# Start-up of the kernel: order and split of the activation load, and the first weight unit's split moved ahead of the input's split

A Trainium2 kernel in raw Bass, reviewed for correctness before it was run.

## The reference

~~~python
import math
import jax, jax.numpy as jnp
from jax import lax
import numpy as np
D_MODEL = 1024
BATCH = 1
SEQ = 256
DEPTH = 2
N_MIXERS = 2
N_META = 16
D_FF = 2816
CONV_WIDTH = 3
HEAD_DIM = 64
V_DIM = 2 * HEAD_DIM
N_HEADS = D_MODEL // (2 * HEAD_DIM)
ROT_DIM = HEAD_DIM // 4
ROPE_THETA = 500000.0
Q_BLOCK = 128
FRONT_PAD = Q_BLOCK - N_META
N_CONV_LAYERS = (DEPTH + N_MIXERS - 1) // N_MIXERS
N_ATTN_LAYERS = DEPTH // N_MIXERS
NORM_EPS = 1e-6
SUBLN_EPS = 1e-5
NEG_INF = -1e30
def rms_norm(t, g, eps=NORM_EPS):
    t32 = t.astype(jnp.float32)
    t32 = t32 * lax.rsqrt(jnp.mean(t32 * t32, axis=-1, keepdims=True) + eps)
    return t32.astype(t.dtype) * g.astype(t.dtype)
def swiglu(h, w_gu, w_down):
    g, u = jnp.split(h @ w_gu, 2, axis=-1)
    return (jax.nn.silu(g) * u) @ w_down
def short_conv_mixer(h, w_in, conv_w, w_out):
    b, c, xt = jnp.split(h @ w_in, 3, axis=-1)
    u = c * xt
    u = lax.conv_general_dilated(
        u, conv_w[:, None, :].astype(u.dtype),
        window_strides=(1,), padding=((CONV_WIDTH - 1, 0),),
        dimension_numbers=('NWC', 'WIO', 'NWC'),
        feature_group_count=u.shape[-1])
    return (b * u) @ w_out
def partial_rope(t, cos, sin):
    half = ROT_DIM // 2
    t1 = t[..., :half]
    t2 = t[..., half:ROT_DIM]
    c = cos[None, :, None, None, :]
    s = sin[None, :, None, None, :]
    return jnp.concatenate([t1 * c - t2 * s, t1 * s + t2 * c, t[..., ROT_DIM:]], axis=-1)
def diff_attention_mixer(h, w_qkv, lam_p, subln_g, w_o, lambda_init):
    bsz, seq_len, d = h.shape
    dt = h.dtype
    q, k, v = jnp.split(h @ w_qkv, 3, axis=-1)
    q = q.reshape(bsz, seq_len, N_HEADS, 2, HEAD_DIM)
    k = k.reshape(bsz, seq_len, N_HEADS, 2, HEAD_DIM)
    v = v.reshape(bsz, seq_len, N_HEADS, V_DIM)
    pos = jnp.arange(seq_len, dtype=jnp.float32)
    inv_freq = ROPE_THETA ** (-jnp.arange(0, ROT_DIM, 2, dtype=jnp.float32) / ROT_DIM)
    ang = pos[:, None] * inv_freq[None, :]
    cos = jnp.cos(ang).astype(dt)
    sin = jnp.sin(ang).astype(dt)
    q = partial_rope(q, cos, sin)
    k = partial_rope(k, cos, sin)
    q = jnp.pad(q, ((0, 0), (FRONT_PAD, 0), (0, 0), (0, 0), (0, 0))).transpose(0, 2, 3, 1, 4)
    k = jnp.pad(k, ((0, 0), (FRONT_PAD, 0), (0, 0), (0, 0), (0, 0))).transpose(0, 2, 3, 1, 4)
    v = jnp.pad(v, ((0, 0), (FRONT_PAD, 0), (0, 0), (0, 0))).transpose(0, 2, 1, 3)
    lp = seq_len + FRONT_PAD
    lam32 = lam_p.astype(jnp.float32)
    lam = (jnp.exp(jnp.sum(lam32[0] * lam32[1])) - jnp.exp(jnp.sum(lam32[2] * lam32[3]))
           + lambda_init)
    scale = HEAD_DIM ** -0.5
    outs = []
    for j in range(lp // Q_BLOCK):
        q0, q1 = j * Q_BLOCK, (j + 1) * Q_BLOCK
        qb = q[:, :, :, q0:q1]
        kb = k[:, :, :, :q1]
        vb = v[:, :, :q1]
        s = jnp.einsum('bhcqd,bhckd->bhcqk', qb, kb).astype(jnp.float32) * scale
        qi = jnp.arange(q0, q1)[:, None]
        ki = jnp.arange(q1)[None, :]
        mask = (ki <= qi) & (ki >= FRONT_PAD)
        p = jax.nn.softmax(jnp.where(mask, s, NEG_INF), axis=-1)
        a = p[:, :, 0] - lam * p[:, :, 1]
        outs.append(jnp.einsum('bhqk,bhkv->bhqv', a.astype(dt), vb))
    o = jnp.concatenate(outs, axis=2)[:, :, FRONT_PAD:]
    o = rms_norm(o, subln_g, SUBLN_EPS) * (1.0 - lambda_init)
    o = o.transpose(0, 2, 1, 3).reshape(bsz, seq_len, d)
    return o @ w_o
def first_inputs(seed: int = 0) -> dict:
    key = jax.random.key(seed)
    ks = jax.random.split(key, 20)
    def nrm(k, shape, scale):
        return jax.random.normal(k, shape, jnp.float32) * scale
    def gains(k, shape):
        return 1.0 + nrm(k, shape, 0.02)
    D = D_MODEL
    return {
        'x': nrm(ks[0], (BATCH, SEQ, D), 1.0),
        'meta_tokens': nrm(ks[1], (N_META, D), 1.0),
        'ln_ffn1': gains(ks[2], (DEPTH, 2, D)),
        'ffn1_w_gu': nrm(ks[3], (DEPTH, D, 2 * D_FF), D ** -0.5),
        'ffn1_w_down': nrm(ks[4], (DEPTH, D_FF, D), D_FF ** -0.5),
        'ln_mix': gains(ks[5], (DEPTH, 2, D)),
        'conv_w_in': nrm(ks[6], (N_CONV_LAYERS, D, 3 * D), D ** -0.5),
        'conv_w': nrm(ks[7], (N_CONV_LAYERS, CONV_WIDTH, D), CONV_WIDTH ** -0.5),
        'conv_w_out': nrm(ks[8], (N_CONV_LAYERS, D, D), D ** -0.5),
        'attn_w_qkv': nrm(ks[9], (N_ATTN_LAYERS, D, 3 * D), D ** -0.5),
        'attn_lambda': nrm(ks[10], (N_ATTN_LAYERS, 4, HEAD_DIM), 0.1),
        'attn_subln_g': gains(ks[11], (N_ATTN_LAYERS, V_DIM)),
        'attn_w_o': nrm(ks[12], (N_ATTN_LAYERS, D, D), D ** -0.5),
        'ln_ffn2': gains(ks[13], (DEPTH, 2, D)),
        'ffn2_w_gu': nrm(ks[14], (DEPTH, D, 2 * D_FF), D ** -0.5),
        'ffn2_w_down': nrm(ks[15], (DEPTH, D_FF, D), D_FF ** -0.5),
    }
def first_block(x, meta_tokens, ln_ffn1, ffn1_w_gu, ffn1_w_down, ln_mix,
              conv_w_in, conv_w, conv_w_out, attn_w_qkv, attn_lambda,
              attn_subln_g, attn_w_o, ln_ffn2, ffn2_w_gu, ffn2_w_down):
    bsz = x.shape[0]
    meta = jnp.broadcast_to(meta_tokens.astype(x.dtype)[None], (bsz, N_META, x.shape[-1]))
    h = jnp.concatenate([meta, x], axis=1)
    for i in range(DEPTH):
        f = swiglu(rms_norm(h, ln_ffn1[i, 0]), ffn1_w_gu[i], ffn1_w_down[i])
        h = h + 0.5 * rms_norm(f, ln_ffn1[i, 1])
        hn = rms_norm(h, ln_mix[i, 0])
        j = i // N_MIXERS
        if i % N_MIXERS == 0:
            m = short_conv_mixer(hn, conv_w_in[j], conv_w[j], conv_w_out[j])
        else:
            lambda_init = 0.8 - 0.6 * math.exp(-0.3 * i)
            m = diff_attention_mixer(hn, attn_w_qkv[j], attn_lambda[j],
                                     attn_subln_g[j], attn_w_o[j], lambda_init)
        h = h + rms_norm(m, ln_mix[i, 1])
        f = swiglu(rms_norm(h, ln_ffn2[i, 0]), ffn2_w_gu[i], ffn2_w_down[i])
        h = h + 0.5 * rms_norm(f, ln_ffn2[i, 1])
    return h[:, N_META:]
HGRN_HEADS = 4
HGRN_KEY = 128
HGRN_VAL = 128
HGRN_KW = HGRN_HEADS * HGRN_KEY
HGRN_VW = HGRN_HEADS * HGRN_VAL
HGRN_CHUNK = 64
POOL_WINDOWS = (2, 4, 8, 16)
POOL_GROUP = 128
POOL_WIDTH = POOL_GROUP * len(POOL_WINDOWS)
FOX_HEADS = 16
FOX_HEAD_DIM = 64
FOX_WIDTH = FOX_HEADS * FOX_HEAD_DIM
FOX_BLOCK = 128
EVEN_IN = 2 * HGRN_KW + 2 * HGRN_VW + 2 * POOL_WIDTH
EVEN_MIX = HGRN_VW + POOL_WIDTH
ODD_IN = 4 * FOX_WIDTH + FOX_HEADS
N_EVEN = (DEPTH + 1) // 2
N_ODD = DEPTH // 2
EPS = 1e-6
def rms_norm_2(x, g):
    xf = x.astype(jnp.float32)
    y = xf * lax.rsqrt(jnp.mean(xf * xf, axis=-1, keepdims=True) + EPS)
    return (y * g.astype(jnp.float32)).astype(x.dtype)
def hgrn2_chunked(q, k, v, logf):
    b_, s_, h_, kd = q.shape
    vd = v.shape[-1]
    nc = s_ // HGRN_CHUNK
    def to_chunks(t):
        return t.reshape(b_, nc, HGRN_CHUNK, h_, t.shape[-1]).transpose(1, 0, 3, 2, 4)
    causal = jnp.tril(jnp.ones((HGRN_CHUNK, HGRN_CHUNK), dtype=bool))
    def step(state, inp):
        qc, kc, vc, gc = inp
        cum = jnp.cumsum(gc, axis=2)
        diff = cum[:, :, :, None, :] - cum[:, :, None, :, :]
        decay = jnp.where(causal[:, :, None], jnp.exp(jnp.minimum(diff, 0.0)), 0.0)
        scores = jnp.einsum('bhtk,bhsk,bhtsk->bhts', qc, kc, decay)
        out = (jnp.einsum('bhts,bhsv->bhtv', scores, vc)
               + jnp.einsum('bhtk,bhkv->bhtv', qc * jnp.exp(cum), state))
        last = cum[:, :, -1:, :]
        state = (jnp.exp(last[:, :, 0, :])[..., None] * state
                 + jnp.einsum('bhsk,bhsv->bhkv', kc * jnp.exp(last - cum), vc))
        return state, out
    s0 = jnp.zeros((b_, h_, kd, vd), jnp.float32)
    _, out = lax.scan(step, s0, (to_chunks(q), to_chunks(k), to_chunks(v), to_chunks(logf)))
    return out.transpose(1, 0, 3, 2, 4).reshape(b_, s_, h_, vd)
def multiscale_pool(u):
    b_, s_, _ = u.shape
    groups = u.reshape(b_, s_, len(POOL_WINDOWS), POOL_GROUP)
    csum = jnp.cumsum(groups, axis=1)
    csum = jnp.concatenate([jnp.zeros_like(csum[:, :1]), csum], axis=1)
    pos = jnp.arange(s_)
    outs = []
    for gi, w in enumerate(POOL_WINDOWS):
        cg = csum[:, :, gi]
        lagged = jnp.concatenate([jnp.zeros((b_, w - 1, POOL_GROUP), cg.dtype), cg[:, :s_ - w + 1]], axis=1)
        count = jnp.minimum(pos + 1, w).astype(cg.dtype)[None, :, None]
        outs.append((cg[:, 1:] - lagged) / count - groups[:, :, gi])
    return jnp.stack(outs, axis=2)
def even_mixer(h, w_in, lower, onorm_g, pool_w, pool_scale, w_out):
    b_, s_, _ = h.shape
    proj = (h @ w_in).astype(jnp.float32)
    cuts = [HGRN_KW, 2 * HGRN_KW, 2 * HGRN_KW + HGRN_VW, 2 * HGRN_KW + 2 * HGRN_VW,
            2 * HGRN_KW + 2 * HGRN_VW + POOL_WIDTH]
    q, f, i, g_a, u, g_b = jnp.split(proj, cuts, axis=-1)
    lb = lower.astype(jnp.float32)
    forget = lb + (1.0 - lb) * jax.nn.sigmoid(f)
    logf = jnp.log(forget)
    key = 1.0 - forget
    kh = lambda t: t.reshape(b_, s_, HGRN_HEADS, HGRN_KEY)
    o_a = hgrn2_chunked(kh(q), kh(key), i.reshape(b_, s_, HGRN_HEADS, HGRN_VAL), kh(logf))
    o_a = rms_norm_2(o_a, onorm_g.reshape(HGRN_HEADS, HGRN_VAL)).reshape(b_, s_, HGRN_VW) * jax.nn.silu(g_a)
    pooled = multiscale_pool(u)
    o_b = jnp.einsum('bsgc,gcd->bsgd', pooled, pool_w.astype(jnp.float32)).reshape(b_, s_, POOL_WIDTH)
    o_b = o_b * pool_scale.astype(jnp.float32) * jax.nn.silu(g_b)
    mixed = jnp.concatenate([o_a, o_b], axis=-1).astype(h.dtype)
    return mixed @ w_out
def odd_mixer(h, w_in, b_f, qnorm_g, knorm_g, w_out):
    b_, s_, _ = h.shape
    proj = (h @ w_in).astype(jnp.float32)
    q, k, v, g, fl = jnp.split(proj, [FOX_WIDTH, 2 * FOX_WIDTH, 3 * FOX_WIDTH, 4 * FOX_WIDTH], axis=-1)
    hd = lambda t: t.reshape(b_, s_, FOX_HEADS, FOX_HEAD_DIM)
    q = rms_norm_2(hd(q), qnorm_g).transpose(0, 2, 1, 3)
    k = rms_norm_2(hd(k), knorm_g).transpose(0, 2, 1, 3)
    v = hd(v).transpose(0, 2, 1, 3)
    logf = jax.nn.log_sigmoid(fl + b_f.astype(jnp.float32))
    cumf = jnp.cumsum(logf, axis=1).transpose(0, 2, 1)
    scale = FOX_HEAD_DIM ** -0.5
    outs = []
    for blk in range(s_ // FOX_BLOCK):
        q0 = blk * FOX_BLOCK
        q1 = q0 + FOX_BLOCK
        logits = (jnp.einsum('bhqd,bhkd->bhqk', q[:, :, q0:q1], k[:, :, :q1]) * scale
                  + cumf[:, :, q0:q1, None] - cumf[:, :, None, :q1])
        mask = jnp.arange(q0, q1)[:, None] >= jnp.arange(q1)[None, :]
        probs = jax.nn.softmax(jnp.where(mask, logits, -jnp.inf), axis=-1)
        outs.append(jnp.einsum('bhqk,bhkd->bhqd', probs, v[:, :, :q1]))
    o = jnp.concatenate(outs, axis=2).transpose(0, 2, 1, 3).reshape(b_, s_, FOX_WIDTH)
    o = o * jax.nn.silu(g)
    return o.astype(h.dtype) @ w_out
def second_inputs(seed: int = 0) -> dict:
    key = jax.random.key(seed)
    ks = jax.random.split(key, 16)
    nrm = jax.random.normal
    f32 = jnp.float32
    return {
        'x': nrm(ks[0], (BATCH, SEQ, D_MODEL), f32),
        'c': nrm(ks[1], (BATCH, D_MODEL), f32),
        'norm_g': 1.0 + 0.05 * nrm(ks[2], (DEPTH, D_MODEL), f32),
        'ada_w': 0.5 * D_MODEL ** -0.5 * nrm(ks[3], (DEPTH, D_MODEL, 3 * D_MODEL), f32),
        'ada_b': 0.02 * nrm(ks[4], (DEPTH, 3 * D_MODEL), f32),
        'hgrn_lb': 0.1 * nrm(ks[5], (DEPTH + 1, HGRN_KW), f32),
        'even_w_in': D_MODEL ** -0.5 * nrm(ks[6], (N_EVEN, D_MODEL, EVEN_IN), f32),
        'hgrn_onorm_g': 1.0 + 0.05 * nrm(ks[7], (N_EVEN, HGRN_VW), f32),
        'pool_w': POOL_GROUP ** -0.5 * nrm(ks[8], (N_EVEN, len(POOL_WINDOWS), POOL_GROUP, POOL_GROUP), f32),
        'pool_scale': 1.0 + 0.05 * nrm(ks[9], (N_EVEN, POOL_WIDTH), f32),
        'even_w_out': EVEN_MIX ** -0.5 * nrm(ks[10], (N_EVEN, EVEN_MIX, D_MODEL), f32),
        'odd_w_in': D_MODEL ** -0.5 * nrm(ks[11], (N_ODD, D_MODEL, ODD_IN), f32),
        'fox_b_f': jax.random.uniform(ks[12], (N_ODD, FOX_HEADS), f32, 1.0, 4.0),
        'fox_qnorm_g': 1.0 + 0.05 * nrm(ks[13], (N_ODD, FOX_HEAD_DIM), f32),
        'fox_knorm_g': 1.0 + 0.05 * nrm(ks[14], (N_ODD, FOX_HEAD_DIM), f32),
        'odd_w_out': FOX_WIDTH ** -0.5 * nrm(ks[15], (N_ODD, FOX_WIDTH, D_MODEL), f32),
    }
def second_block(x, c, norm_g, ada_w, ada_b, hgrn_lb, even_w_in, hgrn_onorm_g, pool_w, pool_scale,
              even_w_out, odd_w_in, fox_b_f, fox_qnorm_g, fox_knorm_g, odd_w_out):
    lower = jnp.cumsum(jax.nn.softmax(hgrn_lb.astype(jnp.float32), axis=0), axis=0)
    cond = jax.nn.silu(c)
    for l in range(DEPTH):
        mod = cond @ ada_w[l] + ada_b[l]
        shift, scale, gate = jnp.split(mod, 3, axis=-1)
        h = rms_norm_2(x, norm_g[l]) * (1.0 + scale[:, None, :]) + shift[:, None, :]
        j = l // 2
        if l % 2 == 0:
            y = even_mixer(h, even_w_in[j], lower[l], hgrn_onorm_g[j], pool_w[j], pool_scale[j], even_w_out[j])
        else:
            y = odd_mixer(h, odd_w_in[j], fox_b_f[j], fox_qnorm_g[j], fox_knorm_g[j], odd_w_out[j])
        x = x + gate[:, None, :] * y
    return x
def setup_inputs(seed=0):
    out = dict(first_inputs(seed))
    for name, value in second_inputs(seed + 1).items():
        if name != "x":
            out[name + "_2"] = value
    return out
def reference(
    x, meta_tokens, ln_ffn1, ffn1_w_gu, ffn1_w_down, ln_mix, conv_w_in, conv_w, conv_w_out,
    attn_w_qkv, attn_lambda, attn_subln_g, attn_w_o, ln_ffn2, ffn2_w_gu, ffn2_w_down, c_2,
    norm_g_2, ada_w_2, ada_b_2, hgrn_lb_2, even_w_in_2, hgrn_onorm_g_2, pool_w_2, pool_scale_2,
    even_w_out_2, odd_w_in_2, fox_b_f_2, fox_qnorm_g_2, fox_knorm_g_2, odd_w_out_2,
):
    x = first_block(
        x, meta_tokens, ln_ffn1, ffn1_w_gu, ffn1_w_down, ln_mix, conv_w_in, conv_w, conv_w_out,
        attn_w_qkv, attn_lambda, attn_subln_g, attn_w_o, ln_ffn2, ffn2_w_gu, ffn2_w_down,
    )
    return second_block(
        x, c_2, norm_g_2, ada_w_2, ada_b_2, hgrn_lb_2, even_w_in_2, hgrn_onorm_g_2, pool_w_2,
        pool_scale_2, even_w_out_2, odd_w_in_2, fox_b_f_2, fox_qnorm_g_2, fox_knorm_g_2,
        odd_w_out_2,
    )
_drawn_inputs = setup_inputs
def setup_inputs(seed=0):
    import zlib
    import numpy as np
    out = dict(_drawn_inputs(seed))
    spreads = {}
    factors = {'attn_subln_g': 4.893,
     'ln_ffn2': 3.231,
     'norm_g_2': 5.641,
     'ada_b_2': 5.787,
     'hgrn_lb_2': 8.0,
     'hgrn_onorm_g_2': 8.0,
     'pool_scale_2': 8.0,
     'fox_b_f_2': 4.202,
     'fox_qnorm_g_2': 8.0,
     'fox_knorm_g_2': 8.0}
    for name, (base, spread) in spreads.items():
        noise = np.random.default_rng([zlib.crc32(name.encode()), seed]).standard_normal(out[name].shape)
        drawn = base * np.exp(spread * noise) if base else spread * noise
        out[name] = __import__('jax').numpy.asarray(drawn.astype(out[name].dtype))
    for name, factor in factors.items():
        out[name] = (out[name] * factor).astype(out[name].dtype)
    return out
~~~

## The kernel before

This version passed the check below.

Parts that the change does not touch are left out, as marked.

~~~python
import numpy as np
import concourse.bass as bass
from concourse import mybir
from contextlib import ExitStack
F32 = mybir.dt.float32
F32R = mybir.dt.float32r
I32 = mybir.dt.int32
BF16 = mybir.dt.bfloat16
ALU = mybir.AluOpType
ACT = mybir.ActivationFunctionType
AX = mybir.AxisListType
P = 128
D = 1024
DC = D // P
META = 16
SEQ = 256
T = META + SEQ
FF = 2816
FC = FF // P
HALF = FC // 2
W8, W11 = DC * P, HALF * P
SLOTS = 4
HEADS = 8
LEVELS = 7
LAMBDA_INIT = 0.8 - 0.6 * float(np.exp(-0.3))
NEG = -1e30
STAGES = [("gu0", 11), ("dn0", 4), ("cin", 6), ("cout", 2), ("gu1", 11), ("dn1", 4),
          ("gu2", 11), ("dn2", 4), ("ain", 6), ("aout", 2), ("gu3", 11), ("dn3", 4),
          ("ein", 6), ("eout", 2), ("oin", 8), ("oout", 2)]
QUADS = dict(STAGES)
FIRST_QUAD = {}
# ... lines 32 to 35 left out
ALL_QUADS = _q
# ... lines 37 to 46 left out
REAL = ("aout", "resa", "pre3", "gu3", "dn3", "res3", "pree", "ein", "preo", "oin")
def toks(phase):
    return slice(META, T) if phase in REAL else slice(0, T)
def width(phase):
    return SEQ if phase in REAL else T
# ... lines 52 to 61 left out
N_PARAMS = _n
# ... lines 63 to 66 left out
N_CONSTS = _n
# ... lines 68 to 82 left out
def build(nc, w8, w11, ada_w, params_in, consts_in, masks_in, pool_w, bands_in, fl_w, x_in, out):
    ctx = ExitStack()
    with ctx:
        def sb(name, shape, dt=F32):
            return ctx.enter_context(nc.sbuf_tensor(name, shape, dt))
        def sem(name):
            return ctx.enter_context(nc.semaphore(name))
# ... lines 90 to 118 left out
        KA = P + META
        SCORE_AT = ((T, 0, KA), (0, KA, T))
# ... lines 121 to 151 left out
        HG_BANK = (0, 1, 2, 3, 6, 7, 0, 1, 2, 3, 6, 7, 2, 3, 6, 7)
        HG_PLACE = (4, 5, 6, 7, 0, 1, 2, 3, 12, 13, 14, 15, 20, 21, 22, 23)
        HG_CHUNKS = (4, 5, 6, 7, 0, 1, 2, 3)
        PAIRS, GATES = 8, 8
# ... lines 156 to 170 left out
        bank = [ctx.enter_context(nc.psum_tensor(f"bank{i}", [P, 512], F32)) for i in range(8)]
        STAT, ADA = bank[4], bank[5]
# ... lines 173 to 175 left out
        cum_in = sem("cum_in")
        params_in_, x_in_, tables_in = sem("params_in"), sem("x_in"), sem("tables_in")
        act_b, vec_b, pe_b = (Steps(sem(n)) for n in ("scalar_softmax_steps", "vector_softmax_steps", "tensor_softmax_steps"))
        act, vec, pe, pool = (Steps(sem(n)) for n in ("scalar_steps", "vector_steps", "tensor_steps", "gpsimd_steps"))
# ... lines 180 to 186 left out
        CH = [str(c) for c in range(DC)]
# ... lines 188 to 202 left out
        ENTER_ACT = (["hi0", "sq0", "hi1", "sq1"] + [f"{a}{c + e}" for c in (2, 4, 6) for a in ("hi", "sq") for e in (0, 1)])
        ENTER_VEC = ["t0", "h0", "t1", "lo0", "h1", "t2", "lo1", "h2", "t4", "lo2", "lo3", "h4", "t6", "lo4", "lo5", "h6",
                     "lo6", "lo7"]
        def together(c):
            return slice(c, c + 1) if c < 2 else slice(c, c + 2)
        def h_step(c):
            return f"h{c}" if c < 2 else f"h{c - c % 2}"
# ... lines 210 to 266 left out
        UNITS = SLOTS * QUADS["ain"]
        PERIODS = range(HEADS + 3)
# ... lines 269 to 338 left out
        HG_VEC = [f"{a}{h}" for h in range(4) for a in ("fg", "key", "fm")] + [f"q{h}" for h in range(4)] + ["dg0", "dg1"]
# ... lines 340 to 351 left out
        FOX_PERIODS = range(PAIRS + 3)
# ... lines 353 to 373 left out
                act.phase(f"fhi{p - 3}", ["hi"])
            if pair(p):
                act.phase(f"fq{p}", ["sq"])
                act.phase(f"c{u + 1}", ["c"])
            if pair(p - 2):
                act.phase(f"ft{p - 2}", ["t0", "t1"])
            if pair(p):
                act.phase(f"fk{p}", ["sq"])
                act.phase(f"c{u + 2}", ["c"])
            if pair(p - 1):
                act.phase(f"fv{p - 1}", ["vn"])
                act.phase(f"fe{p - 1}", ["e0A", "e0B", "e1A", "e1B"])
        for p in FOX_PERIODS:
            u = GATES + 3 * p
            if pair(p):
                vec.phase(f"d{u}", ["d"])
            if pair(p - 3):
                vec.phase(f"flo{p - 3}", ["lo"])
            if pair(p - 2):
                vec.phase(f"fs{p - 2}", ["r", "p0A", "p0B", "p1A", "p1B"])
            if pair(p - 1):
                vec.phase(f"fqk{p - 1}", ["q0", "q1", "k0", "k1"])
            if pair(p):
                vec.phase(f"d{u + 1}", ["d"])
                vec.phase(f"d{u + 2}", ["d"])
            if pair(p - 1):
                vec.phase(f"fm{p - 1}", ["m0A", "m0B", "m1A", "m1B", "n"])
            if pair(p - 2):
                vec.phase(f"ff{p - 2}", ["full"])
        pe.phase("fl", ["fl"])
        for p in FOX_PERIODS:
            if pair(p - 1):
                pe.phase(f"fn{p - 1}", ["n", "vt"])
            if pair(p - 2):
                pe.phase(f"ft{p - 2}", ["t0", "t1"])
                pe.phase(f"fo{p - 2}", ["o"])
            if pair(p - 1):
                pe.phase(f"fs{p - 1}", ["s0", "s1"])
        vec.phase("oout", ["h0", "h1", "h2", "h3"], 2)
        GAIN = {"pre0": ("ln_ffn1", 0), "res0": ("half", 0), "prec": ("ln_mix", 0), "resc": ("ln_mix", 8),
                "pre1": ("ln_ffn2", 0), "res1": ("half", 1), "pre2": ("ln_ffn1", 16), "res2": ("half", 2),
                "prea": ("ln_mix", 16), "resa": ("ln_mix", 24), "pre3": ("ln_ffn2", 16), "res3": ("half", 3)}
        def gain(phase, c):
            name, first = GAIN[phase]
            return half_g[:, first, c:c + 1] if name == "half" else par(name, first + c)
        IN_PRE = {"gu0": "pre0", "cin": "prec", "gu1": "pre1", "gu2": "pre2", "ain": "prea", "gu3": "pre3",
                  "ein": "pree", "oin": "preo"}
        def out1_bank(stage, i, s):
            if stage == "eout":
                return bank[((6, 7, 0, 1), (2, 3, 5, 6))[i][s]]
            if stage == "aout":
                return bank[((0, 1, 2, 5), (4, 6, 3, 7))[i][s]]
            if stage == "oout":
                return bank[((0, 1, 2, 5), (3, 6, 7, 0))[i][s]]
            return bank[s]
        def one_behind(eng, n, body):
            body(0, True, False)
            with eng.Fori(1, n - 1) as j:
                body(j, False, False)
            body(n - 1, False, True)
        block = ctx.enter_context(nc.Block())
        @block.sync
        def _(sp):
            sp.dma_start(prm[:, :], params_in).then_inc(params_in_, 16)
            sp.dma_start(h[:, :, :], x_in).then_inc(x_in_, 16)
            def load_tables():
                sp.dma_start(cst[:, :], consts_in).then_inc(tables_in, 16)
                sp.dma_start(lvl_mask[:, :, :], masks_in).then_inc(tables_in, 16)
                sp.dma_start(poolw[:, :, :], pool_w).then_inc(tables_in, 16)
                sp.dma_start(flw[:, :, :], fl_w).then_inc(tables_in, 16)
                sp.dma_start(work[:, :, :], bands_in).then_inc(tables_in, 16)
            def load(stage, i):
                src, n = (w11, W11) if wide(stage) else (w8, W8)
                q = FIRST_QUAD[stage] + i
                for s in range(SLOTS):
                    if not (isinstance(i, int) and q == 0):
                        sp.wait_ge(w_lo_ready, SLOTS * q - SLOTS + s + 1)
                    sp.dma_start(raw[:, s, 0:n],
                                 src[bass.ds(unit_base(stage) + SLOTS * i + s, 1), :, :].rearrange("a p n -> (a p) n")
                                 ).then_inc(raw_in[s], 16)
            def load_ada(k, i):
                if isinstance(i, int) and i == 0:
                    if k:
                        sp.wait_ge(vec.sem, vec.at(f"dn{k - 1}", "ar"))
                else:
                    sp.wait_ge(vec.sem, gu_step(vec, f"gu{k}", "ar", i - 1))
                sp.dma_start(ada_raw[:, :, :], ada_w[bass.ds(12 * k + i, 1), :, :, :].rearrange("a p k n -> (a p) k n")
                             ).then_inc(ada_in, 16)
            for stage, n in STAGES:
                k = int(stage[-1]) if stage[:2] in ("gu", "dn") else None
                load(stage, 0)
                if stage[:2] == "gu":
                    load_ada(k, 0)
                if stage[:2] == "dn":
                    load_ada(k, 11)
                if stage == "cin":
                    load_tables()
                if stage[:2] == "gu":
                    load(stage, 1)
                    load_ada(k, 1)
                with sp.Fori(2 if stage[:2] == "gu" else 1, n) as i:
                    load(stage, i)
                    if stage[:2] == "gu":
                        load_ada(k, i)
            sp.wait_ge(vec.sem, vec.at("oout", "h3", 0))
            sp.dma_start(out[:, 0:4, :], h[:, 0:4, META:T]).then_inc(out_done, 16)
            for s in range(SLOTS):
                sp.wait_ge(vec.sem, vec.at("oout", f"h{s}", 1))
                sp.dma_start(out[:, 4 + s, :], h[:, 4 + s, META:T]).then_inc(out_done, 16)
            sp.wait_ge(out_done, 16 * 5)
        @block.scalar
        def _(sc):
            def split_hi(stage, i, s, a=0):
                n = W11 if wide(stage) else W8
                q = FIRST_QUAD[stage] + i
                sc.wait_ge(raw_in[s], 16 * q + 16)
                if not (isinstance(i, int) and q == 0):
                    sc.wait_ge(unit_done, SLOTS * q - SLOTS + s + 1)
                sc.activation(w_hi[:, s, a:n], raw[:, s, a:n], ACT.Copy).then_inc(w_hi_ready, 1)
            def split_next(stage, i, s):
                if isinstance(i, int) and i == QUADS[stage] - 1:
                    nxt = stage_after(stage)
                    if nxt:
                        split_hi(nxt, 0, s)
                else:
                    split_hi(stage, i + 1, s)
            def quads(stage, body):
                body(0)
                if QUADS[stage] > 2:
                    with sc.Fori(1, QUADS[stage] - 1) as i:
                        body(i)
                body(QUADS[stage] - 1)
            def rsqrt(phase, src, dst, scale, eps, ready):
                n = src.shape[1]
                sc.wait_ge(*ready)
                sc.activation(ln_t[:, 0:n], src, ACT.Ln, bias=eps[:, :], scale=scale).then_inc(act.step(phase, "ln"), 1)
                sc.wait_ge(act.sem, act.at(phase, "ln"))
                sc.activation(dst, ln_t[:, 0:n], ACT.Exp, scale=-0.5).then_inc(act.step(phase, "r"), 1)
            def res_norm(phase):
                n = width(phase)
                rsqrt(phase, STAT[:, 0:n], r_t[:, 0:n], 1.0 / D, eps6, (pe.sem, pe.at(phase, "ss")))
            def upper(phase, c):
# ... lines 516 to 520 left out
            def enter(phase, stage):
                for step in ENTER_ACT:
# ... lines 523 to 528 left out
                    if step == "sq3":
                        split_hi(stage, 0, 3)
                for s in range(SLOTS):
                    if stage == "ain" and s == 3:
                        sc.wait_ge(unit_done, SLOTS * FIRST_QUAD["ain"] + 2)
                        sc.activation(q_raw[0], bank[4][:, 0:T], ACT.Copy).then_inc(act.step("first", "q"), 1)
                        sc.activation(k_raw[0], bank[6][:, 0:T], ACT.Copy).then_inc(act.step("first", "k"), 1)
                    split_hi(stage, 1, s)
            def token_norm(phase, src=bank[2]):
                n = width(phase)
# ... lines 539 to 579 left out
                gu_quad(1)
                with sc.Fori(2, 10) as i:
                    gu_quad(i)
                gu_quad(10)
                sc.preload_act_table_set("natural_log_exp_and_others")
                ada(d + "a", 12 * k + 11)
                first = GAIN[f"res{k}"][1]
                def dn_quad(i):
                    q = FIRST_QUAD[d] + i
                    for p in range(2):
                        o = 2 * i + p
                        split_next(d, i, 2 * p)
                        sc.wait_ge(unit_done, SLOTS * q + 2 * p + 2)
                        if not isinstance(i, int) or i > 0:
                            sc.wait_ge(pool.sem, pool.at(d + "s", f"add{p}", i - 1))
                        sc.activation(sq[:, p, 0:n], bank[2 * p][:, 0:n], ACT.Square).then_inc(act.step(d, f"sq{p}"), 1)
                        sc.activation(f[:, bass.ds(o, 1), 0:n].rearrange("p a t -> p (a t)"), bank[2 * p][:, 0:n],
                                      ACT.Copy, scale=half_g[:, first, bass.ds(o, 1)]).then_inc(act.step(d, f"f{p}"), 1)
                        if not (isinstance(i, int) and i == 3 and p == 1):
                            split_next(d, i, 2 * p + 1)
                quads(d, dn_quad)
                res_norm(f"res{k}")
            def evacuate(stage, n, t0=0):
                def quad(i):
                    q = FIRST_QUAD[stage] + i
                    for s in range(SLOTS):
                        sc.wait_ge(unit_done, SLOTS * q + s + 1)
                        sc.activation(arena[:, bass.ds((SLOTS * i + s) * n, n)], bank[s][:, t0:t0 + n], ACT.Copy
                                      ).then_inc(act.step(stage, f"e{s}"), 1)
                        split_next(stage, i, s)
                quads(stage, quad)
            def out1(stage, res):
                n = width(stage)
                for i in range(2):
                    q = FIRST_QUAD[stage] + i
                    for s in range(SLOTS):
                        o = SLOTS * i + s
                        sc.wait_ge(unit_done, SLOTS * q + s + 1)
                        if o >= 2:
                            sc.wait_ge(pool.sem, pool.at(stage, f"add{o - 2}"))
                        sc.activation(sq[:, o % 2, 0:n], out1_bank(stage, i, s)[:, 0:n], ACT.Square).then_inc(act.step(stage, f"sq{s}"), 1)
                        sc.activation(f[:, o, 0:n], out1_bank(stage, i, s)[:, 0:n], ACT.Copy, scale=gain(res, o)).then_inc(act.step(stage, f"f{s}"), 1)
                        if stage == "aout" and o < 3:
                            split_hi(stage, 1, s, 6 * P)
                        elif o < 7:
                            split_next(stage, i, s)
                res_norm(res)
            def split_quads(stage, after=None):
                def quad(i):
                    for s in range(SLOTS):
                        split_next(stage, i, s)
                quad(1)
                with sc.Fori(2, QUADS[stage] - 1) as i:
                    quad(i)
                quad(QUADS[stage] - 1)
            sc.preload_act_table(ACT.Silu)
            sc.wait_ge(params_in_, 16)
            sc.activation(cond[:, :], par("c", 0, DC), ACT.Silu).then_inc(act.step("setup", "cond"), 1)
            sc.preload_act_table_set("natural_log_exp_and_others")
            sc.wait_ge(pe.sem, pe.at("setup", "lams"))
            sc.activation(lam_exp[:, :], bank[0][:, 0:2], ACT.Exp).then_inc(act.step("setup", "lame"), 1)
            sc.wait_ge(vec.sem, vec.at("setup", "lb2"))
            sc.activation(lb3[:, :, :], lb3[:, :, :], ACT.Exp).then_inc(act.step("setup", "lbe"), 1)
            sc.wait_ge(pool.sem, pool.at("setup", "one"))
            sc.wait_ge(x_in_, 16)
            for c in range(DC):
                upper("pre0", c)
            for s in range(SLOTS):
                split_hi("gu0", 0, s)
                square("pre0", 2 * s)
                square("pre0", 2 * s + 1)
            for s in range(SLOTS):
                split_hi("gu0", 1, s)
            ffn(0)
            enter("prec", "cin")
            token_norm("prec")
            def conv_upper(c):
                sc.wait_ge(vec.sem, vec.at("cin0" if c == 0 else f"cin{3 * c + 2}", f"full{c}"))
                sc.activation(a_hi[:, c, :], arena[:, (3 * c + 1) * T:(3 * c + 2) * T], ACT.Copy).then_inc(act.step("conv", f"hi{c}"), 1)
            conv_upper(0)
            for u in range(4, SLOTS * QUADS["cin"]):
                split_next("cin", u // SLOTS, u % SLOTS)
                if u % 3 == 2:
                    conv_upper(u // 3)
            out1("cout", "resc")
            enter("pre1", "gu1")
            ffn(1)
            enter("pre2", "gu2")
            ffn(2)
            enter("prea", "ain")
            def att_done(u):
                sc.wait_ge(unit_done, SLOTS * FIRST_QUAD["ain"] + u + 1)
            def att_split(u):
                if u >= SLOTS:
                    split_next("ain", u // SLOTS, u % SLOTS)
            def raw_q(h):
                att_done(3 * h)
                sc.activation(q_raw[h % 2], (bank[3] if h == 1 else bank[3 * h % 2])[:, 0:T], ACT.Copy
                              ).then_inc(act.step(f"q{h}", "q"), 1)
            def raw_k(h):
                att_done(3 * h + 1)
                sc.activation(k_raw[h % 2], bank[(3 * h + 1) % 2][:, 0:T], ACT.Copy).then_inc(act.step(f"k{h}", "k"), 1)
            def attn_t(h):
                sc.wait_ge(pe.sem, pe.at(f"tr{h}", "tr"))
                sc.activation(atm[0:META, :], bank[7][0:META, 0:SEQ], ACT.Copy).then_inc(act.step(f"at{h}", "atm"), 1)
                sc.activation(at1, bank[7][:, SEQ:2 * SEQ], ACT.Copy).then_inc(act.step(f"at{h}", "at1"), 1)
                sc.activation(at2, bank[3][:, 0:P], ACT.Copy).then_inc(act.step(f"at{h}", "at2"), 1)
            def out_square(h):
                sc.wait_ge(pe.sem, pe.at(f"o{h}", "o"))
                sc.activation(sq[:, 0, 0:SEQ], bank[3][:, P:P + SEQ], ACT.Square).then_inc(act.step(f"osq{h}", "osq"), 1)
            def values(h):
                sc.wait_ge(pe.sem, pe.at(f"s{h}", "vt"))
                sc.activation(vn[:, 0:2, :].rearrange("p a v -> p (a v)"), bank[5][:, 0:2 * P], ACT.Copy
                              ).then_inc(act.step(f"vn{h}", "vn"), 1)
                sc.activation(vn[0:META, 2, :], bank[5][0:META, 2 * P:3 * P], ACT.Copy).then_inc(act.step(f"vn{h}", "vm"), 1)
            def out_norm(h):
                if h:
                    sc.wait_ge(vec.sem, vec.at(f"full{h - 1}", "full"))
                rsqrt(f"on{h}", bank[7][:, 0:SEQ], r_t[:, 0:SEQ], 1.0 / P, eps5, (pe.sem, pe.at(f"oss{h}", "oss")))
            def exps(h):
                sc.wait_ge(vec.sem, vec.at(f"max{h}", "n"))
                for c in range(2):
                    for b, (src, at, n) in enumerate(SCORE_AT):
                        i = 2 * c + b
                        sc.activation(probs[:, c, at:at + n], bank[(4, 6)[c]][:, src:src + n], ACT.Exp, scale=0.125,
                                      bias=small[:, 8 + i:9 + i], accum_out=small[:, 16 + i:17 + i]
                                      ).then_inc(act.step(f"e{h}", "AB"[b].join(["e", str(c)])), 1)
            def upper_out(h):
                sc.wait_ge(vec.sem, vec.at(f"full{h}", "full"))
                sc.activation(a_hi[:, h, META:T], head_out, ACT.Copy).then_inc(act.step(f"hi{h}", "hi"), 1)
            def early_hi(phase, s):
                sc.wait_ge(raw_in[s], 16 * (FIRST_QUAD["aout"] + 1) + 16)
                sc.wait_ge(pe.sem, pe.at("early", f"u{s}"))
# ... lines 713 to 744 left out
            ffn(3)
            split_hi("ein", 0, 3)
            pre("pree", lambda c: vec.at("res3", h_step(c)))
            sc.preload_act_table(ACT.Sigmoid)
# ... lines 749 to 892 left out
        def _(ve):
            def split_lo(stage, i, s, a=0):
                n = W11 if wide(stage) else W8
                q = FIRST_QUAD[stage] + i
# ... lines 897 to 899 left out
            def split_next(stage, i, s):
                if isinstance(i, int) and i == QUADS[stage] - 1:
                    nxt = stage_after(stage)
                    if nxt:
                        split_lo(nxt, 0, s)
                else:
                    split_lo(stage, i + 1, s)
            def quads(stage, body):
                body(0)
# ... lines 909 to 946 left out
            def enter(res, phase, stage):
                ts, n = toks(phase), width(phase)
                ve.wait_ge(act.sem, act.at(res, "r"))
                for step in ENTER_VEC:
                    c = int(step[-1])
                    if step[0] == "t":
                        normed(phase, c, n)
                    elif step[0] == "h":
                        added(phase, c, ts, n)
                    else:
                        lower(phase, c)
                split_lo(stage, 0, 3)
            def add_mod(k):
                ve.wait_ge(pe.sem, pe.at(f"dn{k}", "ada"))
# ... lines 961 to 963 left out
            def ffn(k):
# ... lines 965 to 991 left out
                for s in range(SLOTS):
                    split_lo(g, 1, s)
                ada(g + "q", 0, 0, act.at(g + "q", "am"))
                ve.wait_ge(act.sem, act.at(f"pre{k}s", "r"))
# ... lines 996 to 1010 left out
                            ada(g, i, i - 1, act.at(g, "am", i - 1))
                        ve.wait_ge(unit_done, SLOTS * q + 2 * p + 2)
                        ve.wait_ge(vec.sem, gu_step(vec, g, f"lo{p}", i - 1))
                        up(g, p, bank[2 * p + 1])
                        full(g, p, i)
                        split_next(g, i, 2 * p + 1)
                        lower_a(g, p, i)
                gu_quad(1)
                with ve.Fori(2, 10) as i:
                    gu_quad(i)
                gu_quad(10)
                def dn_quad(i):
                    for s in range(SLOTS):
                        if not (isinstance(i, int) and i == 3 and s == 3):
                            split_next(d, i, s)
                    if isinstance(i, int) and i == 0:
                        ada(d, 11, 0, act.at(d + "a", "am"))
                quads(d, dn_quad)
            def add_halves(stage):
                def quad(i):
                    q = FIRST_QUAD[stage] + i
                    for s in range(SLOTS):
                        part = arena[:, bass.ds((SLOTS * i + s) * SEQ, SEQ)]
                        ve.wait_ge(act.sem, act.at(stage, f"e{s}", i))
                        ve.tensor_tensor(part, part, bank[s][:, 0:SEQ], ALU.add).then_inc(vec.step(stage, f"d{s}"), 1)
                        split_next(stage, i, s)
                quads(stage, quad)
            def evac_out1(stage):
                for o in range(7):
                    if stage == "aout" and o < 3:
                        split_lo(stage, 1, o, 6 * P)
                    else:
                        split_next(stage, o // SLOTS, o % SLOTS)
            ve.wait_ge(params_in_, 16)
            lam = PARAMS["lam"][0]
            ve.tensor_tensor(lam_pair[:, :], prm[:, lam:lam + 3:2], prm[:, lam + 1:lam + 4:2], ALU.mult
                             ).then_inc(vec.step("setup", "lam"), 1)
            for k, (name, first) in enumerate([("ln_ffn1", 8), ("ln_ffn2", 8), ("ln_ffn1", 24), ("ln_ffn2", 24)]):
                ve.tensor_scalar(half_g[:, k, :], par(name, first, 8), 0.5, None, ALU.mult
                                 ).then_inc(vec.step("setup", f"half{k}"), 1)
            ve.tensor_scalar(sub_g[:, :], par("subln_g"), 1.0 - LAMBDA_INIT, None, ALU.mult).then_inc(vec.step("setup", "subg"), 1)
            ve.tensor_scalar(gq[:, :], par("qnorm_g"), 0.125, None, ALU.mult).then_inc(vec.step("setup", "gq"), 1)
            row = [par("hgrn_lb", 4 * i, 4) for i in range(3)]
            ve.tensor_tensor(lbm[:, :], row[0], row[1], ALU.max).then_inc(vec.step("setup", "lbm"), 1)
            own("setup", "lbm")
            ve.tensor_tensor(lbm[:, :], lbm[:, :], row[2], ALU.max).then_inc(vec.step("setup", "lb0"), 1)
            own("setup", "lb0")
            ve.tensor_tensor(lb3[:, 0, :], row[0], lbm[:, :], ALU.subtract).then_inc(vec.step("setup", "lb1"), 1)
            ve.tensor_tensor(lb3[:, 1:3, :], prm[:, PARAMS["hgrn_lb"][0] + 4:PARAMS["hgrn_lb"][0] + 12].rearrange("p (r c) -> p r c", r=2),
                             lbm[:, :].unsqueeze(1).broadcast_to([P, 2, 4]), ALU.subtract).then_inc(vec.step("setup", "lb2"), 1)
            ve.wait_ge(act.sem, act.at("setup", "lbe"))
            ve.tensor_tensor(lb[:, 0, :], lb3[:, 0, :], lb3[:, 1, :], ALU.add).then_inc(vec.step("setup", "lbs"), 1)
            own("setup", "lbs")
            ve.tensor_tensor(lb[:, 0, :], lb[:, 0, :], lb3[:, 2, :], ALU.add).then_inc(vec.step("setup", "lbt"), 1)
            own("setup", "lbt")
            ve.reciprocal(lb[:, 1, :], lb[:, 0, :]).then_inc(vec.step("setup", "lbr"), 1)
            own("setup", "lbr")
            ve.tensor_tensor(lb[:, 0, :], lb3[:, 0, :], lb[:, 1, :], ALU.mult).then_inc(vec.step("setup", "lbq"), 1)
            own("setup", "lbq")
            ve.tensor_scalar(lb[:, 1, :], lb[:, 0, :], -1.0, 1.0, ALU.mult, ALU.add).then_inc(vec.step("setup", "lbn"), 1)
            ve.wait_ge(act.sem, act.at("setup", "lame"))
            ve.tensor_tensor(neg_lam[:, :], lam_exp[:, 1:2], lam_exp[:, 0:1], ALU.subtract).then_inc(vec.step("setup", "lamd"), 1)
            own("setup", "lamd")
            ve.tensor_scalar(neg_lam[:, :], neg_lam[:, :], -LAMBDA_INIT, None, ALU.add).then_inc(vec.step("setup", "laml"), 1)
            for c in range(DC):
                lower("pre0", c)
            for s in range(SLOTS):
                split_lo("gu0", 0, s)
            ffn(0)
            enter("res0", "prec", "cin")
            add_mod(0)
            def scaled(phase, step, u, src):
                ve.tensor_tensor(arena[:, u * T:(u + 1) * T], src[:, 0:T], r_x[:, :], ALU.mult).then_inc(vec.step(phase, step), 1)
            def conv_chunk(phase, c):
                c_, x_, b_ = (arena[:, (3 * c + i) * T:(3 * c + i + 1) * T] for i in range(3))
                own(phase, f"e{3 * c + 2}")
                ve.tensor_tensor(x_, c_, x_, ALU.mult).then_inc(vec.step(phase, f"u{c}"), 1)
                own(phase, f"u{c}")
                ve.tensor_scalar(c_, x_, par("conv_w", 16 + c), None, ALU.mult).then_inc(vec.step(phase, f"w2{c}"), 1)
                for back in (1, 2):
                    own(phase, f"w{3 - back}{c}")
                    ve.scalar_tensor_tensor(c_[:, back:T], x_[:, 0:T - back], par("conv_w", 8 * (2 - back) + c),
                                            c_[:, back:T], ALU.mult, ALU.add).then_inc(vec.step(phase, f"w{2 - back}{c}"), 1)
                own(phase, f"w0{c}")
                ve.tensor_tensor(x_, b_, c_, ALU.mult).then_inc(vec.step(phase, f"full{c}"), 1)
            def conv_lower(phase, c):
                ve.wait_ge(act.sem, act.at("conv", f"hi{c}"))
                ve.tensor_tensor(a_lo[:, c, :], arena[:, (3 * c + 1) * T:(3 * c + 2) * T], a_hi[:, c, :].bitcast(F32),
                                 ALU.subtract).then_inc(vec.step(phase, f"lo{c}"), 1)
            for s in range(SLOTS):
                split_lo("cin", 1, s)
            ve.wait_ge(act.sem, act.at("precs", "r"))
            ve.wait_ge(unit_done, SLOTS * FIRST_QUAD["cin"] + SLOTS)
            for u, src in enumerate((bank[4], bank[6], bank[7], bank[3])):
                scaled("cin0", f"e{u}", u, src)
                if u == 2:
                    conv_chunk("cin0", 0)
                    conv_lower("cin0", 0)
            for u in range(SLOTS, SLOTS * QUADS["cin"]):
                ve.wait_ge(unit_done, SLOTS * FIRST_QUAD["cin"] + u + 1)
                scaled(f"cin{u}", f"e{u}", u, bank[u % SLOTS])
                if u % 3 == 2:
                    conv_chunk(f"cin{u}", u // 3)
                split_next("cin", u // SLOTS, u % SLOTS)
                if u % 3 == 2:
                    conv_lower(f"cin{u}", u // 3)
            evac_out1("cout")
            enter("resc", "pre1", "gu1")
            ffn(1)
            enter("res1", "pre2", "gu2")
            add_mod(1)
            ffn(2)
            enter("res2", "prea", "ain")
            add_mod(2)
            for s in range(SLOTS):
                split_lo("ain", 1, s)
            ve.wait_ge(tables_in, 80)
            ve.tensor_copy(ident_b[:, :], ident).then_inc(vec.step("att", "ib"), 1)
            ve.tensor_copy(causal_b[:, :], con("causal")).then_inc(vec.step("att", "cb"), 1)
            ve.wait_ge(act.sem, act.at("preas", "r"))
            ve.tensor_tensor(cos_r, con("cos"), r_x[:, :], ALU.mult).then_inc(vec.step("att", "cr"), 1)
            ve.tensor_tensor(sin_r, con("sin"), r_x[:, :], ALU.mult).then_inc(vec.step("att", "sr"), 1)
            own("att", "sr")
            def att_split(u):
                if u >= SLOTS:
                    split_next("ain", u // SLOTS, u % SLOTS)
            def rope(h):
                b = h % 2
                qr, qx = q_raw[b][:, META:T], q_x[:, 0:SEQ]
                ve.wait_ge(act.sem, act.at(*((f"k{h}", "k") if h else ("first", "k"))))
                ve.tensor_tensor(q_rot[b][:, 0:SEQ], qr, cos_r[:, META:T], ALU.mult).then_inc(vec.step(f"rope{h}", "qc"), 1)
# ... lines 1142 to 1185 left out
            EARLY = 6 * P
# ... lines 1187 to 1218 left out
            for c in (0, 1, 2, 4, 6):
                normed("res3", c, SEQ)
                added("res3", c, slice(META, T), SEQ)
            split_lo("ein", 0, 3)
            pre("pree")
            ar2 = arena[:, 0:32 * SEQ]
# ... lines 1225 to 1381 left out
            def fox_norm(j):
                u = GATES + 3 * j
                ve.wait_ge(act.sem, act.at(f"fn{j}", "r"))
                for e in range(2):
                    ps = slice(64 * e, 64 * e + 64)
                    ve.scalar_tensor_tensor(q_half[ps, e, 0:SEQ], fox_unit(u)[ps, :], gq[ps, :], r_t[ps, 0:SEQ],
                                            ALU.mult, ALU.mult).then_inc(vec.step(f"fqk{j}", f"q{e}"), 1)
                for e in range(2):
                    ps = slice(64 * e, 64 * e + 64)
                    ve.scalar_tensor_tensor(k_all[ps, j, e, :], fox_unit(u + 1)[ps, :], par("knorm_g")[ps, :], r_t[ps, SEQ:512],
                                            ALU.mult, ALU.mult).then_inc(vec.step(f"fqk{j}", f"k{e}"), 1)
# ... lines 1393 to 1500 left out
        def _(te):
# ... lines 1502 to 1611 left out
            def ffn(k):
# ... lines 1613 to 1617 left out
                def dn_quad(i):
                    q = FIRST_QUAD[d] + i
                    for s in range(SLOTS):
                        te.wait_ge(w_lo_ready, SLOTS * q + s + 1)
                        p = s // 2
                        if isinstance(i, int) and i == 0:
                            if s == 0:
                                te.wait_ge(vec.sem, vec.at(g, "lo0", 9))
                            if s == 1:
                                te.wait_ge(vec.sem, vec.at(g, "lo1", 9))
                        elif s % 2 == 0:
                            te.wait_ge(act.sem, act.at(d, f"f{p}", i - 1))
                        if isinstance(i, int) and i == 3 and s == 3:
# ... lines 1631 to 1696 left out
            def scores(h):
                b = h % 2
                te.wait_ge(vec.sem, vec.at(f"rope{h}", "ks"))
                half = [(bank[(4, 6)[c]], slice(64 * c, 64 * c + 64)) for c in range(2)]
                for dst, rows in half:
                    te.matmul(dst[:, T:T + KA], q_rot[b][rows, 0:P], k_rot[b][rows, 0:KA], start=True, stop=False)
                for dst, rows in half:
                    te.matmul(dst[:, 0:T], q_rot[b][rows, P:SEQ], k_rot[b][rows, 0:T], start=False, stop=False)
                for c, (dst, _) in enumerate(half):
                    both = dst[:, KA:KA + 2 * KA].rearrange("p (a t) -> p a t", a=2)[:, :, 0:P]
                    te.matmul(both, ident_b[:, :], causal_b[:, :].unsqueeze(1).broadcast_to([P, 2, P]), start=False, stop=True
# ... lines 1708 to 1810 left out
            def hg_tokens(dst, v, blk):
                te.wait_ge(w_lo_ready, SLOTS * FIRST_QUAD["ein"] + v + 2)
                s = v % SLOTS
                ts = slice(blk * P, (blk + 1) * P)
                out_ = dst[:, blk * SEQ:(blk + 1) * SEQ].rearrange("p (a n) -> p a n", a=2)
                for k in range(DC):
                    ks = slice(k * P, (k + 1) * P)
                    te.matmul(out_, x_hi[:, k, ts], w_hi[:, s:s + 2, ks], start=k == 0, stop=False)
                    te.matmul(out_, x_lo[:, k, ts], w_hi[:, s:s + 2, ks], start=False, stop=False)
# ... lines 1820 to 1968 left out
            def fox_heads(j):
                te.wait_ge(act.sem, act.at(f"ft{j}", "t1"))
                te.wait_ge(act.sem, act.at(f"fv{j}", "vn"))
                for e in range(2):
                    ps = slice(64 * e, 64 * e + 64)
                    te.matmul(bank[7][ps, 0:SEQ], vn[:, 0, ps], probs_t[:, e, 0:SEQ], start=True, stop=False)
                    last = te.matmul(bank[7][ps, P:SEQ], vn[:, 1, ps], probs_t[:, e, SEQ:3 * P], start=False, stop=True)
# ... lines 1976 to 2043 left out
EVEN_ODD = np.concatenate([np.arange(0, 16, 2), np.arange(1, 16, 2)])
# ... lines 2045 to 2095 left out
def layout(i):
# ... lines 2097 to 2103 left out
    p = {
# ... lines 2105 to 2110 left out
        "qnorm_g": np.tile(i["fox_qnorm_g_2"][0], 2)[:, None], "knorm_g": np.tile(i["fox_knorm_g_2"][0], 2)[:, None],
# ... lines 2112 to 2115 left out
    return {
# ... lines 2117 to 2120 left out
        "fl_w": i["odd_w_in_2"][0][:, 4 * D:][:, EVEN_ODD].reshape(DC, P, 16).transpose(1, 0, 2),
        "x_in": x,
    }
def kernel(**inputs):
# ... lines 2125 to 2128 left out
    args = [nc.dram_tensor(n, a.shape, mybir.dt.from_np(a.dtype), kind="ExternalInput").ap() for n, a in arrays.items()]
    out = nc.dram_tensor("out", (P, DC, SEQ), F32, kind="ExternalOutput").ap()
# ... lines 2131 to 2135 left out
~~~

## The change

The change shortens the start of the kernel. The sync queue issues the first weight unit before the activations, and the activations arrive in two halves of four chunks each, so the scalar engine can begin splitting chunks 0 to 3 while the rest is still being loaded. In the meantime the scalar and vector engines split weight unit 0 of `gu0`, which needs only `raw[0]`. The later units keep their old order.

~~~diff
--- before.py
+++ after.py
@@ -434,9 +434,8 @@
         block = ctx.enter_context(nc.Block())
         @block.sync
         def _(sp):
             sp.dma_start(prm[:, :], params_in).then_inc(params_in_, 16)
-            sp.dma_start(h[:, :, :], x_in).then_inc(x_in_, 16)
             def load_tables():
                 sp.dma_start(cst[:, :], consts_in).then_inc(tables_in, 16)
                 sp.dma_start(lvl_mask[:, :, :], masks_in).then_inc(tables_in, 16)
                 sp.dma_start(poolw[:, :, :], pool_w).then_inc(tables_in, 16)
@@ -447,8 +446,11 @@
                 q = FIRST_QUAD[stage] + i
                 for s in range(SLOTS):
                     if not (isinstance(i, int) and q == 0):
                         sp.wait_ge(w_lo_ready, SLOTS * q - SLOTS + s + 1)
+                    elif s == 1:
+                        for half in (slice(0, 4), slice(4, DC)):
+                            sp.dma_start(h[:, half, :], x_in[:, half, :]).then_inc(x_in_, 16)
                     sp.dma_start(raw[:, s, 0:n],
                                  src[bass.ds(unit_base(stage) + SLOTS * i + s, 1), :, :].rearrange("a p n -> (a p) n")
                                  ).then_inc(raw_in[s], 16)
             def load_ada(k, i):
@@ -640,13 +642,16 @@
             sc.activation(lam_exp[:, :], bank[0][:, 0:2], ACT.Exp).then_inc(act.step("setup", "lame"), 1)
             sc.wait_ge(vec.sem, vec.at("setup", "lb2"))
             sc.activation(lb3[:, :, :], lb3[:, :, :], ACT.Exp).then_inc(act.step("setup", "lbe"), 1)
             sc.wait_ge(pool.sem, pool.at("setup", "one"))
-            sc.wait_ge(x_in_, 16)
+            split_hi("gu0", 0, 0)
             for c in range(DC):
+                if c % 4 == 0:
+                    sc.wait_ge(x_in_, 16 if c == 0 else 32)
                 upper("pre0", c)
             for s in range(SLOTS):
-                split_hi("gu0", 0, s)
+                if s:
+                    split_hi("gu0", 0, s)
                 square("pre0", 2 * s)
                 square("pre0", 2 * s + 1)
             for s in range(SLOTS):
                 split_hi("gu0", 1, s)
@@ -1071,11 +1076,12 @@
             ve.wait_ge(act.sem, act.at("setup", "lame"))
             ve.tensor_tensor(neg_lam[:, :], lam_exp[:, 1:2], lam_exp[:, 0:1], ALU.subtract).then_inc(vec.step("setup", "lamd"), 1)
             own("setup", "lamd")
             ve.tensor_scalar(neg_lam[:, :], neg_lam[:, :], -LAMBDA_INIT, None, ALU.add).then_inc(vec.step("setup", "laml"), 1)
+            split_lo("gu0", 0, 0)
             for c in range(DC):
                 lower("pre0", c)
-            for s in range(SLOTS):
+            for s in range(1, SLOTS):
                 split_lo("gu0", 0, s)
             ffn(0)
             enter("res0", "prec", "cin")
             add_mod(0)
~~~

## The check

The check is the build for the chip, then a run in the instruction-level simulator with its race detector on. The run must end, and the outputs must be finite and agree with the reference within bounds. The ways it can end:

A. it passes
B. a data race: two accesses to the same memory (SBUF, PSUM or DRAM) that nothing orders, a PSUM bank conflict among them
C. a semaphore race: a wait that different increments can meet, or an increment or clear that is not ordered with a wait and can change what the wait sees
D. deadlock or hang: instructions wait on each other for ever, whether the build finds the cycle, the simulator stops, or the run times out
E. NaN or inf turns up in an output or on the way
F. wrong values: finite, but they differ from the reference by more than the check allows
G. a read of memory that was never written or still holds another tile's data, or an access out of bounds
H. the build refuses the kernel: no space, an operand or instruction that the hardware rules do not allow, or a check of the builder such as low-precision accumulation
I. the chip stops the program with an error

## The review, before the run

**Activation load, `x_in_` and `h` (least trusted).** Before the change one DMA filled `h` and one wait of 16 covered it. Now `load("gu0", 0)` issues, at `s == 1`, two copies in a row: `sp.dma_start(h[:, half, :], x_in[:, half, :]).then_inc(x_in_, 16)`. No wait stands between them, so both are in flight on one semaphore.

The reader is the scalar engine: `sc.wait_ge(x_in_, 16 if c == 0 else 32)`, evaluated at `c == 0` and `c == 4`.
- The total is 32, so the wait at `c == 4` is exact and can only mean that both halves landed.
- The wait at `c == 0` asks for 16 of a possible 32. Each copy spans 128 partitions and contributes sixteen single increments from sixteen engines. Nine from the first copy and seven from the second also make 16, while seven engines still owe data of `h[:, 0:4, :]`.

The Trainium skill's page on DMA bandwidth and descriptors says this directly: completion is not first-in-first-out per issuing engine, and two DMAs in flight should not share a semaphore. Issue on the same `sp` queue does not close the gap.

The other multi-DMA semaphores shown are waited on only at their full count: `ve.wait_ge(tables_in, 80)` for five loads and `sp.wait_ge(out_done, 16 * 5)` for five stores. `raw_in[s]` has one load in flight per slot because `sp.wait_ge(w_lo_ready, SLOTS * q - SLOTS + s + 1)` gates the next one. The new wait of 16 is the only one in the code shown that asks for less than the DMAs in flight together on its semaphore give.

**Reach of the `elif`.** It runs when `i` is the int 0 and `q == 0`, and then for `s == 1` only. That is once in the kernel, so there are exactly two increments. The slices 0:4 and 4:8 cover all of `h`. `x_in` is an AP and is sliced in the same way as `out[:, 0:4, :]`. Safe.

**Unit 0 split on the scalar engine.** `split_hi("gu0", 0, 0)` waits for `raw_in[0] >= 16`, and that load is now second on the queue. It has no `unit_done` wait at q = 0. The loop's `if s:` prevents a second split, so `w_hi_ready` still counts units 0, 1, 2, 3 in order. Safe.

**Unit 0 split on the vector engine.** `split_lo("gu0", 0, 0)` moves ahead of the `lower` calls, and the loop becomes `range(1, SLOTS)`. There are still four increments of `w_lo_ready` in unit order. Safe.

**Deadlock.** The scalar engine reaches `split_hi` after `lams`, `lb2` and `one`. The vector engine reaches `split_lo` after `lame` and `lbe`, which the scalar engine issues earlier. The sync engine issues all of quad 0 and the `h` halves without waiting on any split. There is no cycle.

**Reuse of `raw[0]`.** Quad 1's load into slot 0 still waits for `w_lo_ready >= 1`. The vector subtraction gives that increment after the scalar copy has finished. Safe, only earlier.

**Tensor engine relying on the old order.** `w_lo_ready >= 1` used to imply that all `lower("pre0", c)` calls had been issued. It no longer does. In the later stages that begin with `enter`, units 0 to 2 are split during the previous stage, before `enter` runs its `lower` steps, so the matmul code there needs more than the `w_lo_ready` counts of those units; it likely waits on the `lo` steps themselves, and that of `gu0` likely does too. Its lines are left out, so a small risk of a data race remains.

**`lower` reading `h`.** Its lines are left out; they likely order it behind the scalar `hi` step. It has no better protection than the scalar wait, so it inherits the weak 16.

**Numerics and shapes.** Only order changes. The arithmetic, dtypes and activation tables (Copy, Square) are the same.

A lucky completion order would give right values. The race detector is on, however, and judges whether the wait has one meaning. It does not.

Chances: A 0.17, B 0.09, C 0.68, D 0.01, E 0.01, F 0.01, G 0.02, H 0.01, I 0.00.

Forecast: C

## The result

The version failed with a semaphore race.

~~~text
SemaphoreRace: Activation (I-982) waits for semaphore $111 x_in >= 16, which can be met by SP (I-54) (incremented it to 16) and also by SP (I-55) (incremented it to 32): on hardware the wait may pass after either.
~~~

## The repair

A later version passed the same check. Against the failing version:

~~~diff
--- before.py
+++ after.py
@@ -168,19 +168,19 @@
             return fox_in[2 * kind + j % 2]
         pool_a = ada_raw[:, :, :].rearrange("p a b -> p (a b)").rearrange("p (g t) -> p g t", g=4)
         pool_b = work[:, :, 0:SEQ]
         bank = [ctx.enter_context(nc.psum_tensor(f"bank{i}", [P, 512], F32)) for i in range(8)]
         STAT, ADA = bank[4], bank[5]
         raw_in = [sem(f"raw_in{s}") for s in range(SLOTS)]
         w_hi_ready, w_lo_ready, unit_done = sem("w_hi_ready"), sem("w_lo_ready"), sem("unit_done")
         ada_in, out_done = sem("ada_in"), sem("out_done")
         cum_in = sem("cum_in")
-        params_in_, x_in_, tables_in = sem("params_in"), sem("x_in"), sem("tables_in")
+        params_in_, x_in_, x_in2, tables_in = sem("params_in"), sem("x_in"), sem("x_in2"), sem("tables_in")
         act_b, vec_b, pe_b = (Steps(sem(n)) for n in ("scalar_softmax_steps", "vector_softmax_steps", "tensor_softmax_steps"))
         act, vec, pe, pool = (Steps(sem(n)) for n in ("scalar_steps", "vector_steps", "tensor_steps", "gpsimd_steps"))
         def par(name, i=0, n=1):
             a = PARAMS[name][0] + i
             return prm[:, a:a + n]
         def con(name):
             a, n = CONSTS[name]
             return cst[:, a:a + n]
         ident = con("ident")
@@ -442,20 +442,20 @@
                 sp.dma_start(flw[:, :, :], fl_w).then_inc(tables_in, 16)
                 sp.dma_start(work[:, :, :], bands_in).then_inc(tables_in, 16)
             def load(stage, i):
                 src, n = (w11, W11) if wide(stage) else (w8, W8)
                 q = FIRST_QUAD[stage] + i
                 for s in range(SLOTS):
                     if not (isinstance(i, int) and q == 0):
                         sp.wait_ge(w_lo_ready, SLOTS * q - SLOTS + s + 1)
                     elif s == 1:
-                        for half in (slice(0, 4), slice(4, DC)):
-                            sp.dma_start(h[:, half, :], x_in[:, half, :]).then_inc(x_in_, 16)
+                        for part, landed in ((slice(0, 4), x_in_), (slice(4, DC), x_in2)):
+                            sp.dma_start(h[:, part, :], x_in[:, part, :]).then_inc(landed, 16)
                     sp.dma_start(raw[:, s, 0:n],
                                  src[bass.ds(unit_base(stage) + SLOTS * i + s, 1), :, :].rearrange("a p n -> (a p) n")
                                  ).then_inc(raw_in[s], 16)
             def load_ada(k, i):
                 if isinstance(i, int) and i == 0:
                     if k:
                         sp.wait_ge(vec.sem, vec.at(f"dn{k - 1}", "ar"))
                 else:
                     sp.wait_ge(vec.sem, gu_step(vec, f"gu{k}", "ar", i - 1))
@@ -640,19 +640,19 @@
             sc.preload_act_table_set("natural_log_exp_and_others")
             sc.wait_ge(pe.sem, pe.at("setup", "lams"))
             sc.activation(lam_exp[:, :], bank[0][:, 0:2], ACT.Exp).then_inc(act.step("setup", "lame"), 1)
             sc.wait_ge(vec.sem, vec.at("setup", "lb2"))
             sc.activation(lb3[:, :, :], lb3[:, :, :], ACT.Exp).then_inc(act.step("setup", "lbe"), 1)
             sc.wait_ge(pool.sem, pool.at("setup", "one"))
             split_hi("gu0", 0, 0)
             for c in range(DC):
                 if c % 4 == 0:
-                    sc.wait_ge(x_in_, 16 if c == 0 else 32)
+                    sc.wait_ge((x_in_, x_in2)[c // 4], 16)
                 upper("pre0", c)
             for s in range(SLOTS):
                 if s:
                     split_hi("gu0", 0, s)
                 square("pre0", 2 * s)
                 square("pre0", 2 * s + 1)
             for s in range(SLOTS):
                 split_hi("gu0", 1, s)
             ffn(0)
~~~

## Which parts matter

Each of these was run through the same check:

- only the part of the repair at lines 177 to 177 (from `params_in_, x_in_, tables_in = sem("params_in"), sem("x_in"), sem("tab`) of the failing version: failed with a semaphore race, as before
- the repair without its part at lines 451 to 452 (from `for half in (slice(0, 4), slice(4, DC)):`) of the failing version: failed with a semaphore race, as before
- the repair without its part at lines 649 to 649 (from `sc.wait_ge(x_in_, 16 if c == 0 else 32)`) of the failing version: deadlocked ("DeadlockException: Deadlock detected! / simulate(): machine quiescent with 68 timeline(s) still parked — deadlock: /   core 0 I-1000: parked on DeviceAcquire { device: Engine { engine: Activation, component: WAIT_STAGE }, role: OTHER, parts: DeviceParts { mask: 65535, mode: 0 } }")

## Why

**The fault.** The failing version splits one load of `h` into two and lets both halves count on one semaphore:

`for half in (slice(0, 4), slice(4, DC)):`
`sp.dma_start(h[:, half, :], x_in[:, half, :]).then_inc(x_in_, 16)`

The sync engine issues the two copies back to back with no wait between them, so both are in flight together. The scalar engine then asks for part of the total:

`sc.wait_ge(x_in_, 16 if c == 0 else 32)`

The branch that issues the copies runs once in the kernel, so `x_in_` receives 16 + 16 = 32. At `c == 4` the wait for 32 needs every increment and has one meaning. At `c == 0` the wait for 16 is meant to say that `h[:, 0:4, :]` has landed, but nothing in the program makes the first copy finish first.

The tool's message states this: the Activation wait `x_in >= 16` "can be met by SP (I-54) (incremented it to 16) and also by SP (I-55) (incremented it to 32)". The two SP instructions fit the two copies, the only increments of `x_in_` in the code shown. The wait for 16 fits the one at `c == 0`. In the simulated order I-54 did bring the count to 16, so the report concerns what the wait allows, not a wrong value that was seen.

The version before had one DMA and one wait of 16, so the question could not arise.

**The repair.** It has three parts, and they work together:
- A second semaphore, `x_in2`, is declared.
- The loop pairs each half with its own semaphore: `for part, landed in ((slice(0, 4), x_in_), (slice(4, DC), x_in2)):`.
- The wait picks the matching one: `sc.wait_ge((x_in_, x_in2)[c // 4], 16)`.

Each semaphore now counts a single copy, and 16 is its full count. This is a cure: the wait now states what the reader needs, and the overlap of load and split is kept. The change of name from `half` to `part` does nothing for the fault.

**The runs of parts.**
- The declaration alone leaves the race.
- Without the change to the loop the race also stays, because both copies still count on `x_in_`. Nothing would then increment `x_in2`, but the race was what the check reported.
- Without the change to the wait the run deadlocks. In code order, the sync engine issues both copies during the first quad without waiting for the scalar engine, and gives 16 to `x_in_` and 16 to `x_in2`. The scalar engine passes its wait for 16 at `c == 0` and reaches the old wait for 32 on `x_in_` at `c == 4`. That count stops at 16, and no later instruction in the code shown would raise it. The message shows I-1000 parked while acquiring Activation's wait stage, which fits a scalar queue held up at a wait, though it names no semaphore.

So the new pairing and the new wait are both needed.

**What is not involved.** The earlier `split_hi("gu0", 0, 0)` and `split_lo("gu0", 0, 0)`, the `if s:` and `range(1, SLOTS)` stand unchanged in the version that passed. So does the place of the copies between the loads of `raw[0]` and `raw[1]`.

**What stays open.** The runs do not show whether the failing version would have produced right values had the check continued. Keeping one semaphore and waiting for 32 before chunk 0 should also remove the ambiguity, at the cost of the overlap; that is not run.

## On a chip

It can do harm on a chip: the Trainium skill's page on DMA bandwidth and descriptors says that completion is not first-in-first-out per issuing engine, and reports stale partitions on trn2 when two DMAs in flight shared a semaphore. Here increments from the second copy could fill the count to 16, and `upper("pre0", c)` for chunks 0 to 3 could then read parts of `h` not yet loaded. This rests on that page and the code; no chip run of this kernel is shown.

## The review in hindsight

The review found the fault and chose the right letter. The deciding step was to treat 16 as a sum rather than as the first copy's signal: "Nine from the first copy and seven from the second also make 16". It then compared the new wait with `ve.wait_ge(tables_in, 80)` and `sp.wait_ge(out_done, 16 * 5)`, which wait for the full count, and so singled out the wait at `c == 0`. It also correctly cleared the wait for 32.

The places it marked safe (the reach of the `elif`, the counts of `w_hi_ready` and `w_lo_ready`, deadlock) are unchanged in the version that passed. The small risk it left open for the tensor engine, which might have relied on the old order of `lower` and unit 0's split, did not show either, since the passing version keeps that reordering.

One gap is minor: its survey of multi-DMA semaphores does not mention `ada_in`, which is also raised by several loads. In the printed code those loads after the first are gated by `vec` steps, and nothing was reported there.

## What to carry to other kernels

When one DMA is split so that a reader can start on the first piece, count the increments on its semaphore again. A wait below the full total, with several DMAs in flight on that semaphore, does not say which of them has landed, or that any has, even if one queue issued them in order. Give each piece its own semaphore and wait for its full 16. Change the increments and the waits together: here, moving only the increments turned the race into a deadlock.
